# A change to a kernel

A Trainium2 kernel in raw Bass for eight cores. Each change is traced through the code before it is run; then its result is given, and at the end why.

## The inputs

From the reference program:

~~~python
D_MODEL = 1024
BATCH = 8
SEQ = 4096
DEPTH = 1
HEAD_DIM = 64
DIL_PAIRS = ((128, 1), (512, 4), (2048, 16))
DIL_HEADS_PER_GROUP = 4
DIL_HEADS = DIL_HEADS_PER_GROUP * len(DIL_PAIRS)
DIL_WIDTH = DIL_HEADS * HEAD_DIM
DIL_OUT = DIL_HEADS_PER_GROUP * HEAD_DIM
DIL_QBLOCK = 64
NA_HEADS = 8
NA_WIDTH = NA_HEADS * HEAD_DIM
GRID_W = 64
NA_KH_MAX = 8
NA_KW = 16
NA_QC = 16
NA_KC = NA_QC + NA_KW
N_EXPERTS = 16
EC_CAPACITY_FACTOR = 2
EXPERT_FF = 1024
ROPE_THETA = 10000.0
EPS = 1e-6
SPLIT_SIZES = (DIL_WIDTH, DIL_WIDTH, DIL_WIDTH, NA_WIDTH, NA_WIDTH, NA_WIDTH, D_MODEL, D_MODEL)
IN_COLS = sum(SPLIT_SIZES)
SPLIT_POINTS = tuple(sum(SPLIT_SIZES[:i + 1]) for i in range(len(SPLIT_SIZES) - 1))
def setup_inputs(seed: int = 0) -> dict:
    key = jax.random.key(seed)
    ks = jax.random.split(key, 16)
    f32 = jnp.float32
    def nrm(k, shape, scale):
        return jax.random.normal(k, shape, f32) * scale
    def gain(k, shape):
        return 1.0 + 0.05 * jax.random.normal(k, shape, f32)
    L = DEPTH
    return {
        'x': nrm(ks[0], (BATCH, SEQ, D_MODEL), 1.0),
        'norm1_g': gain(ks[1], (L, D_MODEL)),
        'w_in': nrm(ks[2], (L, D_MODEL, IN_COLS), D_MODEL ** -0.5),
        'dil_q_norm_g': gain(ks[3], (L, HEAD_DIM)),
        'dil_k_norm_g': gain(ks[4], (L, HEAD_DIM)),
        'na_q_norm_g': gain(ks[5], (L, HEAD_DIM)),
        'na_k_norm_g': gain(ks[6], (L, HEAD_DIM)),
        'na_rpb': nrm(ks[7], (L, NA_HEADS, 2 * NA_KH_MAX - 1, 2 * NA_KW - 1), 0.1),
        'w_dil_branch': nrm(ks[8], (L, DIL_OUT, D_MODEL), DIL_OUT ** -0.5),
        'w_na_branch': nrm(ks[9], (L, NA_WIDTH, D_MODEL), NA_WIDTH ** -0.5),
        'w_out': nrm(ks[10], (L, D_MODEL, D_MODEL), D_MODEL ** -0.5),
        'norm2_g': gain(ks[11], (L, D_MODEL)),
        'w_router': nrm(ks[12], (L, D_MODEL, N_EXPERTS), D_MODEL ** -0.5),
        'w_gate': nrm(ks[13], (L, N_EXPERTS, D_MODEL, EXPERT_FF), D_MODEL ** -0.5),
        'w_up': nrm(ks[14], (L, N_EXPERTS, D_MODEL, EXPERT_FF), D_MODEL ** -0.5),
        'w_down': nrm(ks[15], (L, N_EXPERTS, EXPERT_FF, D_MODEL), EXPERT_FF ** -0.5),
    }
~~~

## The kernel

This version passes the check below. Parts that the changes do not touch are left out, as marked.

~~~python
import numpy as np
from contextlib import ExitStack
import concourse.bass as bass
import concourse.mybir as mybir
from concourse.bass_utils import run_bass_kernel_spmd
F32 = mybir.dt.float32
BF16 = mybir.dt.bfloat16
I32 = mybir.dt.int32
U32 = mybir.dt.uint32
AF = mybir.ActivationFunctionType
ALU = mybir.AluOpType
AX = mybir.AxisListType
S = 4096
D = 1024
NT = 32
EPS = 1e-6
# ... lines 17 to 36 stand in the diff
    c[:, C_IDENT:C_IDENT + 128] = np.eye(128)
    c[:, C_BONES:C_BONES + 128] = ((p[:, None] // 64) == (p[None, :] // 64)) / 64.0
    R = np.zeros((128, 128), np.float32)
# ... lines 40 to 51 left out
    first = np.concatenate([mA & (pk >= 64), mB], axis=1)
    mid = np.concatenate([mA, mB], axis=1)
    last = np.concatenate([mA, mB & (pk < 64)], axis=1)
# ... lines 55 to 59 left out
    tok = np.arange(32)[None, :] * 128 + p[:, None]
    c[:, C_TOK:C_TOK + 32] = tok // 64
    c[:, C_TOK + 32:C_TOK + 64] = tok % 64
    inv = (10000.0 ** (-np.arange(32, dtype=np.float32) / 32)).astype(np.float32)
    pos = np.arange(S, dtype=np.float32)
    ang = (pos[:, None] * inv[None, :]).astype(np.float32)
    cos = np.cos(ang).astype(np.float32).T
# ... lines 67 to 92 stand in the diff
V_COL = {'va': 0, 'vn': 768}
SG_ROW = {'ga': 0, 'gn': 1024}
GV_COL = {'qa': 0, 'ka': 1, 'qn': 2, 'kn': 3}
CW = 256
def build_program():
    nc = bass.Bass("TRN2", target_bir_lowering=False)
    def din(name, shape, dt=F32):
        return nc.dram_tensor(name, list(shape), dt, kind="ExternalInput").ap()
    def dscr(name, shape, dt):
        return nc.dram_tensor(name, list(shape), dt, kind="Internal").ap()
    x_d = din("x", [S, D])
    win_d = din("w_in", [D, 5888])
    g1_d = din("g1", [128, 8])
    gv_d = din("gv", [128, 4])
    g2_d = din("g2rep", [128, D])
# ... lines 108 to 115 stand in the diff
    wr_d = din("w_router", [D, NE])
    wg_d = din("w_gate", [NE, D, D])
    wu_d = din("w_up", [NE, D, D])
    wd_d = din("w_down", [NE, D, D])
# ... lines 120 to 126 stand in the diff
    def sbuf(es, name, shape, dtype):
        uid[0] += 1
        return es.enter_context(nc.sbuf_tensor("sb%d_%s" % (uid[0], name), list(shape), dtype))
    def psum(es, name, shape, dtype):
        uid[0] += 1
        return es.enter_context(nc.psum_tensor("ps%d_%s" % (uid[0], name), list(shape), dtype))
    def sring(es, name, n, shape, dtype):
        return [sbuf(es, "%s%d" % (name, i), shape, dtype) for i in range(n)]
    def pring(es, name, n, shape, dtype):
        return [psum(es, "%s%d" % (name, i), shape, dtype) for i in range(n)]
    with ExitStack() as es:
        def sem(name):
            return es.enter_context(nc.semaphore(name))
# ... lines 140 to 142 left out
        cstb = sbuf(es, "cstb", [128, C_IOTA], BF16)
# ... lines 144 to 148 left out
        ident_b = cstb[:, C_IDENT:C_IDENT + 128]
# ... lines 150 to 159 left out
        cosT = sbuf(esB, "cosT", [128, S], F32)
        sinT = sbuf(esB, "sinT", [128, S], F32)
# ... lines 162 to 242 left out
        psA = pring(esB, "psA", 3, [128, 512], F32)
# ... lines 244 to 247 left out
        rstd = sring(esB, "rstd", 2, [128, 512], F32)
# ... lines 249 to 252 left out
        vst = sring(esB, "vst", 2, [128, 4, CW // 64, 65], BF16)
# ... lines 254 to 262 left out
        b_nrm = sem("b_nrm")
# ... lines 264 to 269 left out
        vst_st = sems("vst_st", 2)
        chunks = []
        for (nm, c0, wd) in W_SEGS:
# ... lines 273 to 275 left out
        for ci, (nm, col0, off) in enumerate(chunks):
# ... lines 277 to 287 left out
        for (n, ci, kd, a, b) in itemsB:
            first_of.setdefault(ci, n)
            chunk_end[ci] = n + 1
        nv_act, nv_dve, ng, nq, nd, nst, nvs = {}, {}, {}, {}, {}, {}, {}
        c_va = c_vd = c_g = c_q = c_d = c_vs = 0
        c_st = [0] * 4
        for (n, ci, kd, a, b) in itemsB:
# ... lines 295 to 306 left out
                c_d += 1
            if kd != 'v':
# ... lines 309 to 314 stand in the diff
                e.wait_ge(b_vact, nv_act[n])
            elif kd == 'v':
# ... lines 317 to 319 left out
            else:
                e.wait_ge(b_nrm, nq[n])
# ... lines 322 to 324 left out
        def B_pe(e):
            e.wait_ge(a_ht, NT)
            for i in range(NB + 2):
                if i < NB:
                    n, ci, kd, j, tb = itemsB[i]
# ... lines 330 to 335 left out
                    if kd == 'v':
                        for c in range(8):
                            ins = e.matmul(ps[:, 0:CW], lhsT=hT[:, c, j * 128:(j + 1) * 128], rhs=wb_[:, c, :],
                                           start=(c == 0), stop=(c == 7))
                    else:
                        for c in range(8):
                            ins = e.matmul(ps[:], lhsT=wb_[:, c, j * 128:(j + 1) * 128],
                                           rhs=hT[:, c, tb * 512:(tb + 1) * 512], start=(c == 0), stop=(c == 7))
                    ins.then_inc(b_mm, 1)
                if 0 <= i - 1 < NB:
                    n, ci, kd, j, tb = itemsB[i - 1]
# ... lines 347 to 352 left out
                if 0 <= i - 2 < NB:
                    n, ci, kd, j, tb = itemsB[i - 2]
                    if kd == 'd':
                        q, d = nq[n], nd[n]
                        e.wait_ge(b_nrm, q)
# ... lines 358 to 360 left out
        def B_act(e):
            e.wait_ge(a_ht, NT)
            e.wait_ge(vones, 2)
            for i in range(NB + 1):
                if i < NB:
                    n, ci, kd, j, tb = itemsB[i]
                    nm = chunks[ci][0]
                    ps = psA[n % 3]
                    if kd == 'v':
                        if j % 2 == 0:
                            e.wait_ge(b_mm, n + 1)
# ... lines 372 to 378 stand in the diff
                        stg_free(e, n)
                        e.activation(out=stg[n % 4][:], in_=ps[:], func=AF.Sigmoid).then_inc(b_sig, 1)
# ... lines 381 to 386 left out
                if 0 <= i - 1 < NB:
                    n, ci, kd, j, tb = itemsB[i - 1]
                    if kd in 'nd':
# ... lines 390 to 393 left out
                        e.activation(out=lnb[q % 2][:], in_=msps[q % 2][:], func=AF.Ln, bias=EPS).then_inc(b_ln, 1)
                        e.wait_ge(b_ln, q)
                        if q > 2:
                            e.wait_ge(b_nrm, q - 2)
                        e.activation(out=rstd[q % 2][:], in_=lnb[q % 2][:], func=AF.Exp, scale=-0.5).then_inc(b_rstd, 1)
        def B_dve(e):
            e.wait_ge(vones, 2)
            e.wait_ge(cs_ld, 32)
            for i in range(NB + 2):
                if i < NB:
                    n, ci, kd, j, tb = itemsB[i]
                    if kd == 'v' and j % 2 == 1:
                        e.wait_ge(b_mm, n + 1)
# ... lines 407 to 413 stand in the diff
                    if kd in 'nd':
                        q, d = nq[n], nd[n]
                        gcol = gv[:, GV_COL[chunks[ci][0]]:GV_COL[chunks[ci][0]] + 1]
                        e.wait_ge(b_rstd, q)
                        if kd == 'n':
                            stg_free(e, n)
                            dst = stg[n % 4]
                        else:
                            if d > 3:
# ... lines 423 to 430 stand in the diff
                        d = nd[n]
                        e.wait_ge(b_rot, d)
                        if d > 2:
                            e.wait_ge(b_add, d - 2)
                        e.tensor_tensor(out=t2[d % 2][:], in0=rotps[d % 2][:], in1=sinT[:, tb * 512:(tb + 1) * 512],
                                        op=ALU.mult).then_inc(b_t2, 1)
# ... lines 437 to 439 left out
                        e.tensor_tensor(out=stg[n % 4][:], in0=t1[d % 2][:], in1=t2[d % 2][:], op=ALU.add).then_inc(b_add, 1)
        def B_pool(e):
# ... lines 442 to 445 left out
            for i in range(NB + 2):
                if i < NB:
                    n, ci, kd, j, tb = itemsB[i]
                    if n == first_of[ci] and ci + 3 < len(chunks):
                        load_wchunk(e, ci + 3)
                if 0 <= i - 2 < NB:
                    n, ci, kd, j, tb = itemsB[i - 2]
                    if kd == 'd':
                        d = nd[n]
                        e.wait_ge(b_nrm, nq[n])
                        if d > 2:
                            e.wait_ge(b_add, d - 2)
                        e.tensor_tensor(out=t1[d % 2][:], in0=qnb[d % 3][:], in1=cosT[:, tb * 512:(tb + 1) * 512],
                                        op=ALU.mult).then_inc(b_t1, 1)
        def B_sp(e):
            for i in range(NB + 2):
                if i < NB:
# ... lines 463 to 474 stand in the diff
                        e.dma_start(out=sgT_d[r0:r0 + 128, tb * 512:(tb + 1) * 512], in_=stg[n % 4][:]).then_inc(stg_st[n % 4], 16)
                if 0 <= i - 1 < NB:
                    n, ci, kd, j, tb = itemsB[i - 1]
                    nm, col0, off = chunks[ci]
                    if kd == 'n':
                        r0 = QK_ROW[nm] + off + j * 128
                        e.wait_ge(b_nrm, nq[n])
                        e.dma_start(out=qkT_d[r0:r0 + 128, tb * 512:(tb + 1) * 512], in_=stg[n % 4][:]).then_inc(stg_st[n % 4], 16)
                if 0 <= i - 2 < NB:
                    n, ci, kd, j, tb = itemsB[i - 2]
                    nm, col0, off = chunks[ci]
                    if kd == 'd':
                        r0 = QK_ROW[nm] + off + j * 128
# ... lines 488 to 520 left out
        for pi, (g, hp) in enumerate(pairs):
# ... lines 522 to 531 left out
        for pi, (g, hp) in enumerate(pairs):
            ost_cnt[pi] = 16 * GD[g] + ost_cnt.get(pi - 2, 0)
        def C_load_V(e, g):
            d = GD[g]
            L = S // d
# ... lines 537 to 589 left out
        def C_pe(e):
            B_done(e)
            for i in range(NC_ + 2):
                if i < NC_:
# ... lines 594 to 596 left out
                    L = S // GD[g]
# ... lines 598 to 654 left out
        def C_act(e):
            B_done(e)
            for i in range(NC_ + 2):
                if i < NC_:
                    pi, r, jj, s_ = itemsC[i]
                    if i == mid_c[pi] and 2 <= pi + 1 < 6:
# ... lines 661 to 663 left out
                        L = S // d
# ... lines 665 to 695 left out
                              in_=q2n[k_][:].rearrange("p (u r) -> p r u", r=d)).then_inc(c_qp, 1)
        def C_done(e):
# ... lines 698 to 737 stand in the diff
            if h >= 1:
                e.wait_ge(d_eh, h)
# ... lines 740 to 850 stand in the diff
        s01 = sring(esE, "s01", 3, [128, 260], F32)
# ... lines 852 to 858 stand in the diff
        lgp = psum(esE, "lgp", [128, 512], F32)
        m1 = sring(esE, "m1", 2, [128, 256], F32)
        m2 = sring(esE, "m2", 2, [128, 256], F32)
        mT = sring(esE, "mT", 2, [128, 8, 512], BF16)
        xt2 = sring(esE, "xt2", 2, [128, D], F32)
        x1 = sring(esE, "x1", 2, [128, D], F32)
        junk2 = sbuf(esE, "junk2", [128, D], BF16)
        ss2 = sring(esE, "ss2", 3, [128, 1], F32)
        rs2 = sring(esE, "rs2", 3, [128, 1], F32)
        rr2 = sring(esE, "rr2", 3, [128, 1], F32)
        h2f = sring(esE, "h2f", 2, [128, D], F32)
        h2b = sring(esE, "h2b", 2, [128, D], BF16)
        tpF = pring(esE, "tpF", 2, [128, 4, 128], F32)
        h2T = sring(esE, "h2T", 2, [128, 8, 128], F32)
# ... lines 873 to 878 stand in the diff
        out_st = sems("out_st", 2)
# ... lines 880 to 884 left out
        e_yT = sem("e_yT")
# ... lines 886 to 900 left out
        def tile_at(u, off):
            t = (u - off) // 4
            return t if (u - off) % 4 == 0 and 0 <= t < NT else None
        def half_at(u, off):
# ... lines 905 to 911 stand in the diff
                t = tile_at(u, 46)
# ... lines 913 to 925 left out
                if t is not None:
                    if t >= 3:
# ... lines 928 to 934 stand in the diff
                    tb, j = q // 16, q % 16
                    ob, hf = j // 2, j % 2
# ... lines 937 to 939 left out
                    e.tensor_tensor(out=mT[tb % 2][:, ob, hf * 256:(hf + 1) * 256], in0=m1[q % 2][:], in1=m2[q % 2][:],
                                    op=ALU.add).then_inc(e_mT, 1)
                t = tile_at(u, 2)
                if t is not None:
# ... lines 944 to 947 left out
                    e.tensor_tensor(out=s01[k_][:], in0=d3[k_][:, 0, :], in1=d3[k_][:, 1, :], op=ALU.add).then_inc(e_sum, 1)
# ... lines 949 to 955 stand in the diff
                if t is not None:
                    k_ = t % 3
                    e.wait_ge(e_rs, t + 1)
                    e.reciprocal(out=rr2[k_][:], in_=rs2[k_][:]).then_inc(e_rr, 1)
# ... lines 960 to 963 left out
                    e.scalar_tensor_tensor(out=h2f[t % 2][:], in0=x1[t % 2][:], scalar=rr2[k_][:, 0:1], in1=g2r[:],
                                           op0=ALU.mult, op1=ALU.mult).then_inc(e_h2f, 1)
# ... lines 966 to 977 left out
                if q is not None:
                    tb, j = q // 16, q % 16
                    ob, hf = j // 2, j % 2
                    hsl = slice(hf * 256, (hf + 1) * 256)
# ... lines 982 to 985 left out
                    e.tensor_tensor(out=m1[q % 2][:], in0=psE[q % 2][:, 0:256], in1=sg[tb % 2][:, ob, hsl], op=ALU.mult).then_inc(e_m, 1)
                    e.tensor_tensor(out=m2[q % 2][:], in0=psE[q % 2][:, 256:512], in1=sg[tb % 2][:, 8 + ob, hsl], op=ALU.mult).then_inc(e_m, 1)
                t = tile_at(u, 4)
                if t is not None:
# ... lines 990 to 992 left out
                    e.reciprocal(out=rd4[k_][:], in_=s3[:, :, 64]).then_inc(e_rd, 1)
# ... lines 994 to 996 left out
                    e.tensor_tensor(out=yAt[k_][:], in0=s3[:, :, 0:64], in1=rd4[k_][:, :, None].to_broadcast([128, 4, 64]),
                                    op=ALU.mult).then_inc(e_yA, 1)
# ... lines 999 to 1006 stand in the diff
                if t is not None:
                    e.wait_ge(e_h2T, 2 * t + 2)
                    for c in range(8):
                        ins = e.matmul(lgp[:, t * NE:(t + 1) * NE], lhsT=h2T[t % 2][:, c, :], rhs=wr[:, c, :],
                                       start=(c == 0), stop=(c == 7))
                    ins.then_inc(e_lg, 1)
                t = tile_at(u, 46)
                if t is not None:
                    e.wait_ge(e_h2f, t + 1)
                    for hf in range(2):
                        if t >= 1:
                            e.wait_ge(e_h2T, 2 * t - 1 + hf)
                        for c in range(4):
                            cc_ = hf * 4 + c
                            ins = e.transpose(tpF[hf][:, c, :], h2f[t % 2][:, cc_ * 128:(cc_ + 1) * 128], ident_f)
                        ins.then_inc(e_tf, 1)
# ... lines 1023 to 1028 stand in the diff
                            e.wait_ge(e_x1, 2 * t - 1 + ch)
                        for c in range(8):
                            ins = e.matmul(psX[ch][:], lhsT=mT[tb % 2][:, c, a * 128:(a + 1) * 128],
                                           rhs=WO[:, c, ch * 512:(ch + 1) * 512], start=(c == 0), stop=(c == 7))
                        ins.then_inc(e_px, 1)
                q = half_at(u, 20)
                if q is not None:
                    tb, j = q // 16, q % 16
                    ob, hf = j // 2, j % 2
                    y_ = yT[tb % 2]
                    bk = psE[q % 2]
                    osl = slice(ob * 128, (ob + 1) * 128)
                    hsl = slice(hf * 256, (hf + 1) * 256)
                    if j == 0:
                        e.wait_ge(e_yT, 4 * tb + 4)
                    if q >= 2:
                        e.wait_ge(e_m, 2 * (q - 1))
# ... lines 1046 to 1052 stand in the diff
                    yA2 = yAt[t % 3][:].rearrange("p h c -> p (h c)")
                    e.wait_ge(e_yA, t + 1)
# ... lines 1055 to 1066 stand in the diff
                e.dma_start(out=sg[tb % 2][:],
                            in_=sgT_d[:, tb * 512:(tb + 1) * 512].rearrange("(o p) t -> p o t", p=128)).then_inc(sg_ld[tb % 2], 16)
            load_gates(0)
            load_gates(1)
            for u in range(NU):
                t = tile_at(u, 48)
                if t is not None:
                    for hf in range(2):
                        e.wait_ge(e_tf, 2 * t + hf + 1)
                        if t >= 2:
                            e.wait_ge(e_lg, t - 1)
                        e.copy(out=h2T[t % 2][:, hf * 4:hf * 4 + 4, :], in_=tpF[hf][:]).then_inc(e_h2T, 1)
# ... lines 1079 to 1085 left out
                if t is not None:
# ... lines 1087 to 1094 left out
                    e.activation(out=rs2[k_][:], in_=ss2[k_][:], func=AF.Sqrt, scale=1.0 / D, bias=EPS).then_inc(e_rs, 1)
                t = tile_at(u, 6)
                if t is not None:
                    tb, a = t // 4, t % 4
# ... lines 1099 to 1105 stand in the diff
            e.wait_ge(e_lgc, 1)
            for k in range(2):
# ... lines 1108 to 1111 left out
        xg = sring(esG, "xg", 12, [128, D], BF16)
# ... lines 1113 to 1491 left out
    return nc
_CACHE = {}
# ... lines 1494 to 1508 stand in the diff
        _CACHE["nc"] = build_program()
    in_maps = []
    for c in range(8):
        m = dict(shared)
        m["x"] = np.ascontiguousarray(x[c])
        in_maps.append(m)
    res = run_bass_kernel_spmd(_CACHE["nc"], in_maps, core_ids=list(range(8)))
    return np.stack([r["out"] for r in res.results], axis=0)
~~~

## The check

Each version is built for the chip and then run in the instruction-level simulator with its race detector on. The run must end, and the outputs must be finite and agree with the reference within bounds. A version can fail by a data race, a semaphore race, a deadlock, NaN or inf, wrong values, a read of memory that it has not written, or a refusal by the build. The simulator fills memory that was never written with NaN and refuses most reads of bytes that still belong to an earlier tile.

## Change 1, to the kernel above

~~~diff
--- before.py
+++ after.py
@@ -17,20 +17,24 @@
 NE = 16
 CAP = 512
 N_BISECT = 28
-NA_VARIANTS = [(2, [0, 1, 2, 3, 4]), (0, [0, 1, 2, 3]), (1, [0, 1, 2, 3]), (30, [28, 29, 30, 31]),
-               (31, [28, 29, 30, 31])]
-NA_TILE0 = [0, 5, 9, 13, 17]
+NA_ROW0 = [0] + [8 * i - 3 for i in range(1, 8)]
+NA_NROW = [12] + [15] * 6 + [11]
+NA_COL0 = [0, 9, 25, 41]
+NA_NCOL = [24, 31, 31, 23]
+NA_VAR = [0] + [1] * 6 + [2]
+NA_VOFF = {}
+_o = 0
+for _m in range(4):
+    for _v, _n in enumerate((12, 15, 11)):
+        NA_VOFF[(_v, _m)] = _o
+        _o += _n * NA_NCOL[_m]
+NA_ECOLS = _o
 C_IDENT, C_BONES, C_RMAT, C_ONES, C_TRIU = 0, 128, 256, 384, 512
 C_DMASK = 640
 C_IOTA = C_DMASK + 2048
 C_RESET = C_IOTA + 512
 C_TOK = C_RESET + 512
 C_TOTAL = C_TOK + 64
-def na_block_info(b):
-    if 2 <= b <= 29:
-        return list(range(b - 2, b + 3)), NA_TILE0[0]
-    v = {0: 1, 1: 2, 30: 3, 31: 4}[b]
-    return NA_VARIANTS[v][1], NA_TILE0[v]
 def host_consts():
     c = np.zeros((128, C_TOTAL), np.float32)
     p = np.arange(128)
@@ -67,26 +71,25 @@
     sin = np.sin(ang).astype(np.float32).T
     cosT = np.tile(cos, (4, 1))
     sinT = np.tile(sin, (4, 1))
-    mask = np.zeros((21, 128, 128), np.float32)
-    dri = np.zeros((21, 128, 128), np.int64)
-    dci = np.zeros((21, 128, 128), np.int64)
-    t = 0
-    for b, kbs in NA_VARIANTS:
-        for kb in kbs:
-            kr = 2 * kb + p // 64
-            kc = p % 64
-            r = 2 * b + p // 64
-            qc = p % 64
+    negm = np.zeros((128, NA_ECOLS), np.float32)
+    dri = np.zeros((128, NA_ECOLS), np.int64)
+    dci = np.zeros((128, NA_ECOLS), np.int64)
+    for m in range(4):
+        for v, i in enumerate((0, 1, 7)):
+            nr, ncol = NA_NROW[i], NA_NCOL[m]
+            o = NA_VOFF[(v, m)]
+            kr = (8 * i + p // 16)[:, None]
+            kc = (16 * m + p % 16)[:, None]
+            q = np.arange(nr * ncol)
+            r = (NA_ROW0[i] + q // ncol)[None, :]
+            qc = (NA_COL0[m] + q % ncol)[None, :]
             rs_ = np.clip(r - 4, 0, 56)
             ws = np.clip(qc - 8, 0, 48)
-            valid = ((kr[:, None] >= rs_[None, :]) & (kr[:, None] < rs_[None, :] + 8) &
-                     (kc[:, None] >= ws[None, :]) & (kc[:, None] < ws[None, :] + 16))
-            mask[t] = valid
-            dri[t] = np.clip(kr[:, None] - r[None, :] + 7, 0, 14)
-            dci[t] = np.clip(kc[:, None] - qc[None, :] + 15, 0, 30)
-            t += 1
-    namask = np.ascontiguousarray(mask.transpose(1, 0, 2))
-    return c, np.ascontiguousarray(cosT), np.ascontiguousarray(sinT), namask, dri, dci
+            valid = (kr >= rs_) & (kr < rs_ + 8) & (kc >= ws) & (kc < ws + 16)
+            negm[:, o:o + nr * ncol] = (valid - 1.0) * 3750.0
+            dri[:, o:o + nr * ncol] = np.clip(kr - r + 7, 0, 14)
+            dci[:, o:o + nr * ncol] = np.clip(kc - qc + 15, 0, 30)
+    return c, np.ascontiguousarray(cosT), np.ascontiguousarray(sinT), negm, dri, dci
 W_SEGS = [('qa', 0, 768), ('ka', 768, 768), ('va', 1536, 768), ('qn', 2304, 512), ('kn', 2816, 512),
           ('vn', 3328, 512), ('ga', 3840, 1024), ('gn', 4864, 1024)]
 QK_ROW = {'qa': 0, 'ka': 768, 'qn': 1536, 'kn': 2048}
@@ -108,8 +111,8 @@
     cst_d = din("consts", [128, C_TOTAL])
     cos_d = din("cosT", [128, S])
     sin_d = din("sinT", [128, S])
-    namask_d = din("namask", [128, 21, 128])
-    nabias_d = din("nabias", [8, 128, 21, 128])
+    negm_d = din("negm", [128, NA_ECOLS])
+    nabias_d = din("nabias", [8, 128, NA_ECOLS])
     wa_d = din("w_dil_branch", [256, D])
     wb_d = din("w_na_branch", [512, D])
     wo_d = din("w_out", [D, D])
@@ -120,7 +123,8 @@
     out_d = nc.dram_tensor("out", [S, D], F32, kind="ExternalOutput").ap()
     qkT_d = dscr("qkT", [2560, S], BF16)
     sgT_d = dscr("sgT", [2048, S], BF16)
-    v_d = dscr("vtok", [S, 1300], BF16)
+    v_d = dscr("vtok", [S, 780], BF16)
+    vn_d = dscr("vntok", [S, 512], BF16)
     dout_d = dscr("dout", [3, S, 260], F32)
     h2_d = dscr("h2", [S, D], BF16)
     uid = [0]
@@ -309,6 +313,10 @@
                 c_st[n % 4] += 1
             nv_act[n], nv_dve[n], ng[n], nq[n], nd[n], nvs[n] = c_va, c_vd, c_g, c_q, c_d, c_vs
             nst[n] = c_st[n % 4]
+        def v_stage(nm, vs_i, j):
+            if nm == 'va':
+                return vst[vs_i % 2][:, j % 4, :, 0:64]
+            return vst[vs_i % 2][:, j % 4].rearrange("p h c -> p (h c)")[:, 0:CW].rearrange("p (h c) -> p h c", c=64)
         def psA_free(e, n):
             _, ci, kd, a, b = itemsB[n]
             if kd == 'v' and a % 2 == 0:
@@ -372,7 +380,7 @@
                             vs_i = nvs[n] if j % 4 == 3 else nvs[n] + 1
                             if vs_i > 2 and j % 4 == 0:
                                 e.wait_ge(vst_st[vs_i % 2], 16 * ((vs_i - 1) // 2))
-                            e.copy(out=vst[vs_i % 2][:, j % 4, :, 0:64],
+                            e.copy(out=v_stage(nm, vs_i, j),
                                    in_=ps[:, 0:CW].rearrange("p (h c) -> p h c", c=64)).then_inc(b_vact, 1)
                     elif kd == 'g':
                         e.wait_ge(b_mm, n + 1)
@@ -407,7 +415,7 @@
                         vs_i = nvs[n] if j % 4 == 3 else nvs[n] + 1
                         if vs_i > 2 and j % 4 == 1:
                             e.wait_ge(vst_st[vs_i % 2], 16 * ((vs_i - 1) // 2))
-                        e.tensor_copy(out=vst[vs_i % 2][:, j % 4, :, 0:64],
+                        e.tensor_copy(out=v_stage(chunks[ci][0], vs_i, j),
                                       in_=psA[n % 3][:, 0:CW].rearrange("p (h c) -> p h c", c=64)).then_inc(b_vdve, 1)
                 if 0 <= i - 1 < NB:
                     n, ci, kd, j, tb = itemsB[i - 1]
@@ -423,8 +431,16 @@
                                 e.wait_ge(b_rot, d - 3)
                                 e.wait_ge(b_t1, d - 3)
                             dst = qnb[d % 3]
-                        e.scalar_tensor_tensor(out=dst[:], in0=psA[n % 3][:], scalar=gcol, in1=rstd[q % 2][:],
-                                               op0=ALU.mult, op1=ALU.mult).then_inc(b_nrm, 1)
+                        if chunks[ci][0] == 'kn':
+                            a_ = psA[n % 3][:].rearrange("p (a m j) -> p m a j", a=8, m=4)
+                            r_ = rstd[q % 2][:].rearrange("p (a m j) -> p m a j", a=8, m=4)
+                            for m in range(4):
+                                ins = e.scalar_tensor_tensor(out=dst[:, m * 128:(m + 1) * 128].rearrange("p (a j) -> p a j", j=16),
+                                                             in0=a_[:, m], scalar=gcol, in1=r_[:, m], op0=ALU.mult, op1=ALU.mult)
+                            ins.then_inc(b_nrm, 1)
+                        else:
+                            e.scalar_tensor_tensor(out=dst[:], in0=psA[n % 3][:], scalar=gcol, in1=rstd[q % 2][:],
+                                                   op0=ALU.mult, op1=ALU.mult).then_inc(b_nrm, 1)
                 if 0 <= i - 2 < NB:
                     n, ci, kd, j, tb = itemsB[i - 2]
                     if kd == 'd':
@@ -463,12 +479,17 @@
                     n, ci, kd, j, tb = itemsB[i]
                     nm, col0, off = chunks[ci]
                     if kd == 'v' and j % 4 == 3:
-                        vc65 = ((V_COL[nm] + off) // 64) * 65
+                        vc65 = (off // 64) * 65
                         wd65 = (CW // 64) * 65
                         e.wait_ge(b_vact, nv_act[n])
                         e.wait_ge(b_vdve, nv_dve[n])
-                        e.dma_start(out=v_d[(j - 3) * 128:(j + 1) * 128, vc65:vc65 + wd65].rearrange("(a p) c -> p a c", p=128),
-                                    in_=vst[nvs[n] % 2][:].rearrange("p a h c -> p a (h c)")).then_inc(vst_st[nvs[n] % 2], 16)
+                        if nm == 'va':
+                            dst = v_d[(j - 3) * 128:(j + 1) * 128, vc65:vc65 + wd65]
+                        else:
+                            dst = vn_d[(j - 3) * 128:(j + 1) * 128, off:off + CW]
+                            wd65 = CW
+                        e.dma_start(out=dst.rearrange("(a p) c -> p a c", p=128),
+                                    in_=vst[nvs[n] % 2][:].rearrange("p a h c -> p a (h c)")[:, :, 0:wd65]).then_inc(vst_st[nvs[n] % 2], 16)
                     elif kd == 'g':
                         r0 = SG_ROW[nm] + off + j * 128
                         e.wait_ge(b_sig, ng[n])
@@ -698,40 +719,49 @@
             for k in range(2):
                 e.wait_ge(ost_st[k], ost_cnt[4 + k])
         esDE = ExitStack()
-        attnB = sbuf(esDE, "attnB", [128, NT, 512], BF16)
+        attnT = sbuf(esDE, "attnT", [128, 4, S], BF16)
         PA = sbuf(esDE, "PA", [128, 2, D], BF16)
         PB = sbuf(esDE, "PB", [128, 4, D], BF16)
-        WO = sbuf(esDE, "WO", [128, 8, D], BF16)
         esD = ExitStack()
         q2 = sring(esD, "q2", 2, [128, S], BF16)
         k2 = sring(esD, "k2", 2, [128, S], BF16)
-        Vn = sbuf(esD, "Vn", [128, NT, 8, 65], BF16)
-        nmf = sbuf(esD, "nmf", [128, 21, 128], F32)
-        nbf = sbuf(esD, "nbf", [128, 21, 128], F32)
-        Eh = sring(esD, "Eh", 3, [128, 21 * 128], BF16)
-        ptn = sring(esD, "ptn", 4, [128, 640], BF16)
-        rdn = sring(esD, "rdn", 4, [128, 1], F32)
-        negm = sbuf(esD, "negm", [128, 21, 128], F32)
-        spn = pring(esD, "spn", 2, [128, 1024], F32)
-        pon = pring(esD, "pon", 3, [128, 512], F32)
+        Vn = sbuf(esD, "Vn", [128, 32, 512], BF16)
+        negm = sbuf(esD, "negm", [128, NA_ECOLS], BF16)
+        nbf = sbuf(esD, "nbf", [128, NA_ECOLS], F32)
+        Eh = sring(esD, "Eh", 4, [128, NA_ECOLS], BF16)
+        ptn = sring(esD, "ptn", 6, [128, 2, 465], BF16)
+        rdn = sring(esD, "rdn", 2, [128, 512], F32)
+        lnd = sbuf(esD, "lnd", [128, 192], F32)
+        ident8 = sbuf(esD, "ident8", [128, 128], BF16)
+        spn = pring(esD, "spn", 2, [128, 2, 512], F32)
+        yb = pring(esD, "yb", 2, [128, 8, 64], F32)
+        db = pring(esD, "db", 2, [128, 8, 64], F32)
         esD.close()
         nm_ld = sem("nm_ld")
         vn_ld = sem("vn_ld")
         q2_ld = sems("q2_ld", 2)
         nb_ld = sem("nb_ld")
-        d_neg = sem("d_neg")
+        d_id8 = sem("d_id8")
         d_eh = sem("d_eh")
         d_s = sem("d_s")
         d_exp = sem("d_exp")
-        d_o = sem("d_o")
+        d_blk = sem("d_blk")
+        d_ln = sem("d_ln")
+        d_ra = sem("d_ra")
         d_rd = sem("d_rd")
         d_att = sem("d_att")
         br_ld = sem("br_ld")
-        ND = 8 * NT
+        NGD = 4 * 32
+        NBLK = 4 * 9
+        ones64 = cstb[:, C_ONES:C_ONES + 64]
+        def na_low(i):
+            return (0, 4, 0) if i == 0 else (0, 7, 1)
+        def na_high(i):
+            return (4, 8, 0) if i == 0 else ((7, 8, 0) if i < 7 else (7, 4, 0))
         def D_load_pair(e, hp):
             k_ = hp % 2
             if hp >= 2:
-                e.wait_ge(d_s, 64 * (hp - 1))
+                e.wait_ge(d_s, 32 * (hp - 1))
             e.dma_start(out=q2[k_][:], in_=qkT_d[1536 + hp * 128:1536 + hp * 128 + 128, :]).then_inc(q2_ld[k_], 16)
             e.dma_start(out=k2[k_][:], in_=qkT_d[2048 + hp * 128:2048 + hp * 128 + 128, :]).then_inc(q2_ld[k_], 16)
         def D_load_bias(e, h):
@@ -740,111 +770,134 @@
             e.dma_start(out=nbf[:], in_=nabias_d[h]).then_inc(nb_ld, 16)
         def D_sp(e):
             C_done(e)
-            e.dma_start(out=nmf[:], in_=namask_d).then_inc(nm_ld, 16)
+            D_load_bias(e, 0)
             D_load_pair(e, 0)
+            D_load_bias(e, 1)
+            D_load_bias(e, 2)
             D_load_pair(e, 1)
-            D_load_bias(e, 0)
-            D_load_bias(e, 1)
-            for h in range(6):
-                D_load_bias(e, h + 2)
-                if h in (2, 4):
-                    D_load_pair(e, h // 2 + 1)
-        def D_make_E(e, h):
-            e.wait_ge(nb_ld, 16 * (h + 1))
-            if h >= 3:
-                e.wait_ge(d_s, 32 * (h - 2))
-            e.scalar_tensor_tensor(out=Eh[h % 3][:].rearrange("p (t q) -> p t q", q=128), in0=nbf[:], scalar=8.0, in1=negm[:],
-                                   op0=ALU.mult, op1=ALU.add).then_inc(d_eh, 1)
+            D_load_bias(e, 3)
+            D_load_bias(e, 4)
+            D_load_pair(e, 2)
+            D_load_bias(e, 5)
+            D_load_bias(e, 6)
+            D_load_pair(e, 3)
+            D_load_bias(e, 7)
+        def D_pool(e):
+            C_done(e)
+            e.dma_start(out=negm[:], in_=negm_d).then_inc(nm_ld, 16)
+            for h in range(8):
+                if h == 0:
+                    e.wait_ge(nm_ld, 16)
+                e.wait_ge(nb_ld, 16 * (h + 1))
+                if h >= 4:
+                    e.wait_ge(d_s, 32 * (h // 2 - 1))
+                e.tensor_tensor(out=Eh[h % 4][:], in0=nbf[:], in1=negm[:], op=ALU.add).then_inc(d_eh, 1)
+                if h == 3:
+                    e.dma_start(out=PA[:], in_=wa_d.rearrange("(c p) n -> p c n", p=128)).then_inc(br_ld, 16)
+                    e.dma_start(out=PB[:], in_=wb_d.rearrange("(c p) n -> p c n", p=128)).then_inc(br_ld, 16)
+        def D_pv(e, n, part, blk, fresh, first, last):
+            hp, i, m = n // 32, (n % 32) // 4, n % 4
+            r0, nr, br = part
+            ncol, c0 = NA_NCOL[m], NA_COL0[m]
+            if first and blk >= 2:
+                e.wait_ge(d_att, blk - 1)
+            seen = NA_COL0[m - 1] + NA_NCOL[m - 1] - c0 if fresh and m else 0
+            spans = [(0, seen), (seen, ncol)] if seen else [(0, ncol)]
+            for is_den in (False, True):
+                bank = (db if is_den else yb)[blk % 2]
+                for (f, t) in spans:
+                    for s_ in range(2):
+                        ps_ = slice(64 * s_, 64 * s_ + 64)
+                        h = 2 * hp + s_
+                        lhsT = ones64 if is_den else Vn[:, i * 4 + m, h * 64:(h + 1) * 64]
+                        p3 = ptn[n % 6][:, s_, r0 * ncol:(r0 + nr) * ncol].rearrange("p (r c) -> p r c", c=ncol)
+                        ins = e.matmul(bank[ps_, br:br + nr, c0 + f:c0 + t], lhsT=lhsT, rhs=p3[:, :, f:t], start=first, stop=last and t == ncol)
+            if last:
+                ins.then_inc(d_blk, 1)
         def D_pe(e):
             C_done(e)
-            for i in range(ND + 2):
-                if i < ND:
-                    h, b = i // NT, i % NT
-                    hp, s_ = h // 2, h % 2
+            e.wait_ge(d_id8, 1)
+            for G in range(NGD + 5):
+                if G < NGD:
+                    hp, i, m = G // 32, (G % 32) // 4, G % 4
                     k_ = hp % 2
-                    if b == 0:
-                        e.wait_ge(d_eh, h + 1)
-                        if s_ == 0:
-                            e.wait_ge(q2_ld[k_], 32 * (hp // 2 + 1))
-                    if i >= 2:
-                        e.wait_ge(d_exp, i - 1)
-                    bs = slice(64 * s_, 64 * s_ + 64)
-                    kbs, tile0 = na_block_info(b)
-                    nk = len(kbs)
-                    sp_ = spn[i % 2]
-                    E_ = Eh[h % 3]
-                    qsl = q2[k_][bs, b * 128:(b + 1) * 128]
-                    for m, kb in enumerate(kbs):
-                        e.matmul(sp_[:, m * 128:(m + 1) * 128], lhsT=k2[k_][bs, kb * 128:(kb + 1) * 128], rhs=qsl,
-                                 start=(m == 0 or m == 4), stop=False)
-                    n1 = min(nk, 4) * 128
-                    ins = e.matmul(sp_[:, 0:n1], lhsT=ident_b, rhs=E_[:, tile0 * 128:tile0 * 128 + n1], start=False, stop=True)
-                    if nk == 5:
-                        ins = e.matmul(sp_[:, 512:640], lhsT=ident_b, rhs=E_[:, (tile0 + 4) * 128:(tile0 + 5) * 128],
-                                       start=False, stop=True)
+                    if G % 32 == 0:
+                        e.wait_ge(d_eh, 2 * hp + 2)
+                        e.wait_ge(q2_ld[k_], 32 * (hp // 2 + 1))
+                    if G >= 2:
+                        e.wait_ge(d_exp, G - 1)
+                    sp_ = spn[G % 2]
+                    nr, ncol = NA_NROW[i], NA_NCOL[m]
+                    w = nr * ncol
+                    q3 = q2[k_][:].rearrange("p (r c) -> p r c", c=64)
+                    for s_ in range(2):
+                        bs = slice(64 * s_, 64 * s_ + 64)
+                        e.matmul(sp_[:, s_, 0:w], lhsT=k2[k_][bs, (i * 4 + m) * 128:(i * 4 + m + 1) * 128],
+                                 rhs=q3[bs, NA_ROW0[i]:NA_ROW0[i] + nr, NA_COL0[m]:NA_COL0[m] + ncol], start=True, stop=False)
+                    vo = NA_VOFF[(NA_VAR[i], m)]
+                    for s_ in range(2):
+                        for hf in range(2):
+                            ps_ = slice(64 * hf, 64 * hf + 64)
+                            ins = e.matmul(sp_[ps_, s_, 0:w], lhsT=ident8[:, 64 * hf:64 * hf + 64],
+                                           rhs=Eh[(2 * hp + s_) % 4][:, vo:vo + w], start=False, stop=True)
                     ins.then_inc(d_s, 1)
-                n = i - 2
+                n = G - 5
                 if n >= 0:
-                    h, b = n // NT, n % NT
-                    kbs, tile0 = na_block_info(b)
-                    nk = len(kbs)
+                    hp, i, m = n // 32, (n % 32) // 4, n % 4
+                    D_pv(e, n, na_high(i), hp * 9 + i + 1, fresh=True, first=(m == 0), last=(m == 3 and i == 7))
+                n = G - 1
+                if 0 <= n < NGD:
+                    hp, i, m = n // 32, (n % 32) // 4, n % 4
                     if n == 0:
-                        e.wait_ge(vn_ld, 64)
+                        e.wait_ge(vn_ld, 16 * 32)
                     e.wait_ge(d_exp, n + 1)
-                    if n >= 3:
-                        e.wait_ge(d_att, n - 2)
-                    for m, kb in enumerate(kbs):
-                        ins = e.matmul(pon[n % 3][:, 0:65], lhsT=ptn[n % 4][:, m * 128:(m + 1) * 128], rhs=Vn[:, kb, h, :],
-                                       start=(m == 0), stop=(m == nk - 1))
-                    ins.then_inc(d_o, 1)
+                    D_pv(e, n, na_low(i), hp * 9 + i, fresh=(i == 0), first=(m == 0 and i == 0), last=(m == 3))
         def D_act(e):
             C_done(e)
-            for q4 in range(4):
-                e.dma_start(out=Vn[:, q4 * 8:(q4 + 1) * 8].rearrange("p k h c -> p k (h c)"),
-                            in_=v_d[q4 * 1024:(q4 + 1) * 1024, 12 * 65:20 * 65].rearrange("(k p) c -> p k c", p=128)).then_inc(vn_ld, 16)
-            for i in range(ND + 2):
-                if i < ND:
-                    nk = len(na_block_info(i % NT)[0])
-                    sp_ = spn[i % 2]
-                    p_ = ptn[i % 4]
-                    n1 = min(nk, 4) * 128
-                    e.wait_ge(d_s, i + 1)
-                    if i >= 4:
-                        e.wait_ge(d_o, i - 3)
-                    ins = e.activation(out=p_[:, 0:n1], in_=sp_[:, 0:n1], func=AF.Exp, scale=0.125)
-                    if nk == 5:
-                        ins = e.activation(out=p_[:, 512:640], in_=sp_[:, 512:640], func=AF.Exp, scale=0.125)
-                    ins.then_inc(d_exp, 1)
-                n = i - 2
-                if n >= 0:
-                    h, b = n // NT, n % NT
-                    e.wait_ge(d_rd, n + 1)
-                    e.activation(out=attnB[:, b, h * 64:(h + 1) * 64], in_=pon[n % 3][:, 0:64], func=AF.Copy,
-                                 scale=rdn[n % 4][:, 0:1]).then_inc(d_att, 1)
+            for m in range(4):
+                for a in range(8):
+                    e.dma_start(out=Vn[a * 16:(a + 1) * 16, :, :].rearrange("j (i m) c -> j m i c", m=4)[:, m],
+                                in_=vn_d.rearrange("(i a m j) c -> a m j i c", a=8, m=4, j=16)[a, m]).then_inc(vn_ld, 16)
+            na = 0
+            for G in range(NGD + 3):
+                if G < NGD:
+                    i, m = (G % 32) // 4, G % 4
+                    w = NA_NROW[i] * NA_NCOL[m]
+                    e.wait_ge(d_s, G + 1)
+                    e.activation(out=ptn[G % 6][:, :, 0:w], in_=spn[G % 2][:, :, 0:w], func=AF.Exp, scale=0.125).then_inc(d_exp, 1)
+                n = G - 6
+                if n >= 0 and n % 4 == 0 and (n % 32) // 4 >= 1:
+                    B = (n // 32) * 9 + (n % 32) // 4
+                    e.wait_ge(d_blk, B + 1)
+                    if na:
+                        e.wait_ge(d_ra, na)
+                    e.activation(out=lnd[:], in_=db[B % 2][:, 5:8, :], func=AF.Ln).then_inc(d_ln, 1)
+                    na += 1
+                    e.wait_ge(d_ln, na)
+                    if B >= 2:
+                        e.wait_ge(d_att, B - 1)
+                    e.activation(out=rdn[B % 2][:, 320:512], in_=lnd[:], func=AF.Exp, scale=-1.0).then_inc(d_ra, 1)
         def D_dve(e):
             C_done(e)
-            e.wait_ge(d_neg, 1)
-            D_make_E(e, 0)
-            D_make_E(e, 1)
-            for i in range(ND + 2):
-                if i < ND and i % NT == 0 and i // NT + 2 < 8:
-                    D_make_E(e, i // NT + 2)
-                n = i - 2
-                if n >= 0:
-                    e.wait_ge(d_o, n + 1)
-                    if n >= 4:
-                        e.wait_ge(d_att, n - 3)
-                    e.reciprocal(out=rdn[n % 4][:], in_=pon[n % 3][:, 64:65]).then_inc(d_rd, 1)
-        def D_pool(e):
-            C_done(e)
-            e.wait_ge(nm_ld, 16)
-            e.tensor_scalar(out=negm[:], in0=nmf[:], scalar1=-1.0, scalar2=30000.0, op0=ALU.add, op1=ALU.mult).then_inc(d_neg, 1)
-            e.wait_ge(d_att, 25)
-            e.dma_start(out=PA[:], in_=wa_d.rearrange("(c p) n -> p c n", p=128)).then_inc(br_ld, 16)
-            e.dma_start(out=PB[:], in_=wb_d.rearrange("(c p) n -> p c n", p=128)).then_inc(br_ld, 16)
-            for c in range(8):
-                e.dma_start(out=WO[:, c, :], in_=wo_d[c * 128:(c + 1) * 128, :]).then_inc(br_ld, 16)
+            e.tensor_scalar(out=ident8[:], in0=ident_b, scalar1=8.0, scalar2=None, op0=ALU.mult).then_inc(d_id8, 1)
+            na = 0
+            for B in range(NBLK):
+                hp, b = B // 9, B % 9
+                nr = 4 if b in (0, 8) else 8
+                t0 = 0 if b == 0 else (8 * b - 4) * 64
+                nd_ = 256 if nr == 4 else 320
+                e.wait_ge(d_blk, B + 1)
+                if B >= 2:
+                    e.wait_ge(d_att, B - 1)
+                e.reciprocal(out=rdn[B % 2][:, 0:nd_], in_=db[B % 2][:, 0:nd_ // 64, :]).then_inc(d_rd, 1)
+                e.wait_ge(d_rd, B + 1)
+                if nr == 8:
+                    na += 1
+                    e.wait_ge(d_ra, na)
+                e.tensor_tensor(out=attnT[:, hp, t0:t0 + nr * 64], in0=yb[B % 2][:, 0:nr, :].rearrange("p r c -> p (r c)"),
+                                in1=rdn[B % 2][:, 0:nr * 64], op=ALU.mult).then_inc(d_att, 1)
         esE = ExitStack()
+        WO = sbuf(esE, "WO", [128, 8, D], BF16)
         wr = sbuf(esE, "wr", [128, 8, NE], F32)
         g2r = sbuf(esE, "g2r", [128, D], F32)
         d3 = sring(esE, "d3", 3, [128, 3, 260], F32)
@@ -852,7 +905,7 @@
         rd4 = sring(esE, "rd4", 3, [128, 4], F32)
         yAt = sring(esE, "yAt", 3, [128, 4, 64], BF16)
         tpE = psum(esE, "tpE", [128, 8, 128], BF16)
-        yT = sring(esE, "yT", 2, [128, 6, 512], BF16)
+        yT = sring(esE, "yT", 2, [128, 2, 512], BF16)
         sg = sring(esE, "sg", 2, [128, 16, 512], BF16)
         psE = pring(esE, "psE", 2, [128, 512], F32)
         psX = pring(esE, "psX", 2, [128, 512], F32)
@@ -873,6 +926,7 @@
         esE.close()
         esDE.close()
         wr_ld = sem("wr_ld")
+        wo_ld = sem("wo_ld")
         d3_ld = sems("d3_ld", 3)
         sg_ld = sems("sg_ld", 2)
         xt2_ld = sems("xt2_ld", 2)
@@ -905,7 +959,7 @@
             q = u - off
             return q if 0 <= q < 128 else None
         def E_sp(e):
-            e.wait_ge(d_att, ND)
+            e.wait_ge(d_att, NBLK)
             e.dma_start(out=wr[:], in_=wr_d.rearrange("(c p) e -> p c e", p=128)).then_inc(wr_ld, 16)
             e.dma_start(out=g2r[:], in_=g2_d).then_inc(wr_ld, 16)
             for u in range(NU):
@@ -928,7 +982,9 @@
                         e.wait_ge(e_sum, 2 * (t - 2))
                     e.dma_start(out=d3[t % 3][:], in_=dout_d[:, t * 128:(t + 1) * 128, :].rearrange("g p c -> p g c")).then_inc(d3_ld[t % 3], 16)
         def E_pool(e):
-            e.wait_ge(d_att, ND)
+            e.wait_ge(d_att, NBLK)
+            for c in range(8):
+                e.dma_start(out=WO[:, c, :], in_=wo_d[c * 128:(c + 1) * 128, :]).then_inc(wo_ld, 16)
             for u in range(NU):
                 q = half_at(u, 22)
                 if q is not None:
@@ -949,7 +1005,7 @@
                     e.wait_ge(e_sum, 2 * t + 1)
                     e.tensor_tensor(out=s01[k_][:], in0=s01[k_][:], in1=d3[k_][:, 2, :], op=ALU.add).then_inc(e_sum, 1)
         def E_dve(e):
-            e.wait_ge(d_att, ND)
+            e.wait_ge(d_att, NBLK)
             e.wait_ge(wr_ld, 32)
             for u in range(NU):
                 t = tile_at(u, 44)
@@ -999,8 +1055,8 @@
             e.wait_ge(e_lg, NT)
             e.tensor_copy(out=lg_all[:].rearrange("p t e -> p (t e)"), in_=lgp[:]).then_inc(e_lgc, 1)
         def E_pe(e):
-            e.wait_ge(d_att, ND)
-            e.wait_ge(br_ld, 160)
+            e.wait_ge(d_att, NBLK)
+            e.wait_ge(br_ld, 32)
             e.wait_ge(wr_ld, 32)
             for u in range(NU):
                 t = tile_at(u, 50)
@@ -1023,6 +1079,8 @@
                 t = tile_at(u, 40)
                 if t is not None:
                     tb, a = t // 4, t % 4
+                    if t == 0:
+                        e.wait_ge(wo_ld, 128)
                     e.wait_ge(e_mT, 16 * (tb + 1))
                     for ch in range(2):
                         if t >= 1:
@@ -1046,7 +1104,8 @@
                     for c in range(2):
                         e.matmul(bk[:, 0:256], lhsT=PA[:, c, osl], rhs=y_[:, c, hsl], start=(c == 0), stop=(c == 1))
                     for c in range(4):
-                        ins = e.matmul(bk[:, 256:512], lhsT=PB[:, c, osl], rhs=y_[:, 2 + c, hsl], start=(c == 0), stop=(c == 3))
+                        ins = e.matmul(bk[:, 256:512], lhsT=PB[:, c, osl],
+                                       rhs=attnT[:, c, tb * 512 + hf * 256:tb * 512 + hf * 256 + 256], start=(c == 0), stop=(c == 3))
                     ins.then_inc(e_br, 1)
                 t = tile_at(u, 6)
                 if t is not None:
@@ -1055,12 +1114,10 @@
                     if t >= 1:
                         e.wait_ge(e_yT, t)
                     for c in range(2):
-                        e.transpose(tpE[:, c, :], yA2[:, c * 128:(c + 1) * 128], ident_b)
-                    for c in range(4):
-                        ins = e.transpose(tpE[:, 2 + c, :], attnB[:, t, c * 128:(c + 1) * 128], ident_b)
+                        ins = e.transpose(tpE[:, c, :], yA2[:, c * 128:(c + 1) * 128], ident_b)
                     ins.then_inc(e_tr, 1)
         def E_act(e):
-            e.wait_ge(d_att, ND)
+            e.wait_ge(d_att, NBLK)
             def load_gates(tb):
                 if tb >= 2:
                     e.wait_ge(e_m, 32 * (tb - 1))
@@ -1099,7 +1156,7 @@
                     e.wait_ge(e_tr, t + 1)
                     if tb >= 2 and a == 0:
                         e.wait_ge(e_br, 16 * (tb - 1))
-                    e.copy(out=yT[tb % 2][:, :, a * 128:(a + 1) * 128], in_=tpE[:, 0:6, :]).then_inc(e_yT, 1)
+                    e.copy(out=yT[tb % 2][:, :, a * 128:(a + 1) * 128], in_=tpE[:, 0:2, :]).then_inc(e_yT, 1)
                 if u % 16 == 6 and 2 <= (u - 6) // 16 < 8:
                     load_gates((u - 6) // 16)
         def E_done(e):
@@ -1494,15 +1551,15 @@
 def kernel(x, norm1_g, w_in, dil_q_norm_g, dil_k_norm_g, na_q_norm_g, na_k_norm_g, na_rpb,
            w_dil_branch, w_na_branch, w_out, norm2_g, w_router, w_gate, w_up, w_down):
     x = np.asarray(x, np.float32)
-    consts, cosT, sinT, namask, dri, dci = host_consts()
+    consts, cosT, sinT, negm, dri, dci = host_consts()
     f = lambda a: np.ascontiguousarray(np.asarray(a, np.float32))
     g1 = f(np.asarray(norm1_g)[0].reshape(8, 128).T)
     gv = f(np.stack([np.tile(np.asarray(g)[0], 2) for g in (dil_q_norm_g, dil_k_norm_g, na_q_norm_g, na_k_norm_g)], axis=1))
     g2rep = f(np.broadcast_to(np.asarray(norm2_g)[0][None, :], (128, D)))
     rpb = np.asarray(na_rpb, np.float32)[0]
-    nabias = f(rpb[:, dri, dci].transpose(0, 2, 1, 3))
+    nabias = f(rpb[:, dri, dci])
     shared = dict(w_in=f(w_in[0]), g1=g1, gv=gv, g2rep=g2rep, consts=consts, cosT=cosT, sinT=sinT,
-                  namask=namask, nabias=nabias, w_dil_branch=f(w_dil_branch[0]), w_na_branch=f(w_na_branch[0]),
+                  negm=negm, nabias=nabias, w_dil_branch=f(w_dil_branch[0]), w_na_branch=f(w_na_branch[0]),
                   w_out=f(w_out[0]), w_router=f(w_router[0]), w_gate=f(w_gate[0]), w_up=f(w_up[0]),
                   w_down=f(w_down[0]))
     if "nc" not in _CACHE:
~~~

### Trace

1. The diff, hunk by hunk.
- Constants: the 21 mask tiles become per-(variant, m) column spans, `NA_ECOLS` = 109 columns × 38 rows = 4142. `host_consts` builds `negm`, `dri`, `dci`.
- Inputs and scratch: `negm_d`, `nabias_d` are reshaped; `v_d` shrinks to 780 columns; `vn_d` is new.
- B: `v_stage` changes the staging of `vst`; `kn` is written permuted by four DVE instructions; B_sp stores `vn` to `vn_d`.
- D: rewritten. `attnT`, `Vn`, `Eh` (4 slots), `ptn` (6), `rdn`, `lnd`, `ident8`; PSUM `spn`, `yb`, `db`; semaphores `d_id8`, `d_blk`, `d_ln`, `d_ra`.
- E: `WO` moves into `esE` with `wo_ld`; `yT` has 2 rows; `PB` reads `attnT`; waits become `NBLK` = 36.
- Host: passes `negm` and the new bias.

2. Geometry. Key column group m=1 covers keys 16..31; `ws = clip(qc - 8, 0, 48)` meets it for qc 9..39, which is 31 columns from 9. m=3 gives 41..63, 23 columns. For i=1 the rows are 5..19; `na_low` gives rows 5..11 at block rows 1..7 of block 1 (start 4), `na_high` gives 12..19 as block 2. For i=7, rows 53..63: low 53..59, high 60..63. Every query row is covered.

3. Key order. The permuted `kn` puts key a*16+j of group m at columns m*128 on; `k2[k_][bs, (i * 4 + m) * 128:...]` reads it. The `Vn` loads take token i*512+a*64+m*16+j into partition a*16+j, slot i*4+m. Mask, K and V agree; 32 loads meet `16 * 32`.

4. Does the flat `vn` staging destroy the ones at column 64 of `vst`? It overwrites flat positions 64, 129 and 194. `W_SEGS` has `va` before `vn`, and the later store takes 256 flat columns. With chunks in segment order nothing needs the ones afterwards. The item order lines are left out.

5. Space. PSUM in D: `spn` 4 banks, `yb` 2, `db` 2, total 8; E's tensors also make 8, so nothing else is held. In SBUF D grows by about 3.8 KB over the old layout; the persistent part is left out, so the total cannot be formed.

6. Bias path. SP's `D_load_bias(h)` waits `d_eh >= h`; Pool's h=4 waits `d_s` 32, and `Eh[0]` was last read by pair 0, whose d_s ends at 32. `D_load_pair(2)` waits 32 also. SP's order (bias 4, pair 2, bias 5) follows the same progress. The cast of `negm` is on GpSimd, which the Trainium skill's DMA page allows only there. No cycle here.

7. Accumulation. m=0 of a fresh block has `start=True` and clears the bank's bits on the quadrants of each half. m=1 splits at seen = 24−9 = 15: the first 15 columns add, the others overwrite since their bits are clear. The later `na_low` part adds to rows already written. Values come out right.

8. Who reads `db` at once? ACT runs `e.activation(out=lnd[:], in_=db[B % 2][:, 5:8, :], func=AF.Ln)` after `d_blk >= B+1`. DVE runs `e.reciprocal(... in_=db[B % 2][:, 0:nd_ // 64, :])` after the same count. `d_rd` is awaited only by DVE, and `d_ra` comes after the reciprocal. Nothing orders these two reads of one bank on the same quadrants. The Trainium skill's PSUM page names ScalarE read against VectorE read on one bank and quadrant as a collision, disjoint columns included. This is a possible fault from block 1 on; whether the two overlap depends on timing, and a read against a read changes no bytes.

9. Now the progress of blocks within a pair. Block i closes in `D_pe` at step G=4i+4 (n=4i+3, low, m=3). ACT normalises it at its G=4i+6, since `n = G - 6` must be 4i. Block i+1 opens at PE step 4i+5 and waits `d_att >= i`, meaning block i−1 done, which ACT served at its trip 4i+2. PE has already issued the scores for 4i+2. Block 2, i=1: step 9 waits d_att 1, satisfied by block 0, which has no ACT part. Block 3: step 13 waits d_att 2, block 1, ACT trip 10. No stall within a pair.

10. The pair boundary. At PE step G=33, the scores of 33 are issued, bringing `d_s` to 34. The high part n=28 opens block 8 and waits d_att 7 (block 6, ACT trip 30): satisfied. Then the low part has n=32: hp=1, i=0, m=0, `first=(m == 0 and i == 0)` true, blk = 9. `D_pv` runs `e.wait_ge(d_att, blk - 1)`, so d_att 8: blocks 0 to 7 done.

11. Who makes the eighth `d_att`? DVE at B=7: b=7, so nr=8, na becomes 7, and it does `e.wait_ge(d_ra, na)` with 7 before its multiply. Block 7 closed at PE step 32, so `d_blk` is 8 and the reciprocal proceeds.

12. Who makes the seventh `d_ra`? ACT, for n=28, in its trip G=34. The body of that trip begins with `e.wait_ge(d_s, G + 1)`, here 35, before the Ln. Trip 33 has n=27, not a multiple of 4, so it skips normalisation. The 35th `d_s` comes from PE's scores at step 34, behind step 33's wait in PE's own program order.

13. Can anything else release it? `d_att` is raised only by DVE's multiply, `d_ra` only by the ACT Exp, `d_s` only by PE. The high part of block 8 raises `d_blk`, not `d_att`, and DVE does not reach B=8. The cycle is PE (d_att 8) → DVE (d_ra 7) → ACT (d_s 35) → PE step 34. It holds on every schedule, from counts alone.

14. Remaining places in E. `WO` is loaded after `d_att` 36 and awaited by `wo_ld` 128 before use; `br_ld` 32 matches two loads; `tpE[:, 0:2, :]` matches two transposes. No new fault there.

15. Weighing. The unordered `db` reads are a possible bank conflict met from block 1. The wait cycle at the turn from pair 0 to pair 1 is certain. The forecast is that the run stops in phase D with PE, DVE and ACT waiting on each other; the bank conflict is the second candidate.

Verdict before the run: it deadlocks (chance of passing: 3 in 100).

### Result

The version failed with a data race.

~~~text
PsumBankConflict: PSUM bank conflict (core 0): Activation READ(ps114_db1) and the earlier DVE READ(ps114_db1) both use PSUM bank 7, partitions 0-31, and nothing orders them: the earlier instruction is DVE instruction #693 and engine Activation is only synchronized with DVE instructions through #692.
Prior Instruction I-23882 : DVE Reciprocal out=[dt.float32@sb106_rdn1_set:[[512, 128], [1, 320]]] in=[dt.float32@ps114_db1_set:[[512, 128], [1, 320]]]  update:S[d_rd]++1
Current Instruction I-20190 : ACT Activation out=[dt.float32@sb107_lnd_set:[[192, 128], [1, 192]]] in=[dt.float32@ps114_db1_set+320:[[512, 128], [1, 192]], 0, 1, 0] func=ActivationFunctionType.Ln  update:S[d_ln]++1
~~~

## Trying a fix

Step 8 found it: ACT's Ln on `db1` is ordered only through DVE #692, not Reciprocal #693. The repair here holds Ln until `d_rd` reaches B+1. Steps 10 to 13 hold too: at `G = 33` block 7 needs normalising one trip earlier, hence `n = G - 5`.

~~~diff
--- before.py
+++ after.py
@@ -866,8 +866,9 @@
                     e.wait_ge(d_s, G + 1)
                     e.activation(out=ptn[G % 6][:, :, 0:w], in_=spn[G % 2][:, :, 0:w], func=AF.Exp, scale=0.125).then_inc(d_exp, 1)
-                n = G - 6
+                n = G - 5
                 if n >= 0 and n % 4 == 0 and (n % 32) // 4 >= 1:
                     B = (n // 32) * 9 + (n % 32) // 4
                     e.wait_ge(d_blk, B + 1)
+                    e.wait_ge(d_rd, B + 1)
                     if na:
                         e.wait_ge(d_ra, na)
~~~

The reciprocal precedes Ln, while the multiply still waits for `d_ra`, so no cycle arises between DVE and ACT. Block 7 is served in trip 33, whose `d_s` 34 PE raises before waiting for `d_att` 8. The last block needing ACT, 34, falls in trip 129, inside the loop. No storage changes. What remains is a fault in code the run had not reached: values, the item order behind the overwritten ones in `vst`, or phase E. Chance of passing: 80 in 100.

The patched version passed the check.

The passing run confirms the two edits together: the conflict report is gone and the wait cycle does not stop the run. Neither hunk was tested alone, and the patched version was not run on a chip. It cures the fault by a real order between the two readers. It gives up the overlap of each Ln with its block's reciprocal and keeps the split of `db` between the engines.

## Why change 1 failed

The deciding rule is on the Trainium skill's PSUM page: two engines on one bank and quadrant need an order, reads and disjoint columns included. Before the change ACT's Copy from `pon` waited for `d_rd`, which followed DVE's reciprocal on the same bank.

For the second fault the rule is that a wait must not depend, even through other engines, on work that its own engine issues only after that wait.

A chip would be harmed when the reads overlap: the page measured `PSUM_COLLISION` and wrong data for a ScalarE read against a VectorE read.

The trace in hindsight. Step 8 found the exact pair but called it "a possible fault" because overlap "depends on timing", and said a read against a read "changes no bytes". The race detector needs only a missing order, so the report did not hang on timing. The PSUM page also says that colliding readers mostly get wrong data.

Step 15 then ranked the deadlock first. That cycle needs block 7 and PE step 33, while the unordered reads begin at block 1, with PE still at about step 10. The printed loops show which is met first.

The cycle in steps 10 to 13 holds on a recount, but no run shows it: the race stopped the first version, and the patched version removes both faults together.

To carry over. When a change lets two different engines access one PSUM bank in the same 32-partition quadrant, look for an order between the two accesses, reads and disjoint columns included. Rank such an unordered pair by its first occurrence, not by whether the timing happens to overlap.
